# A change to a kernel

A Trainium2 kernel in raw Bass. Each change is traced through the code before it is run; then its result is given, and at the end why.

## The inputs

From the reference program:

~~~python
D_MODEL = 1024
BATCH = 1
SEQ = 512
DEPTH = 2
N_MIXERS = 2
N_MLA_LAYERS = (DEPTH + 1) // 2
N_DIFF_LAYERS = DEPTH // 2
MLA_NOPE = 128
MLA_ROPE = 64
MLA_V = 128
MLA_HEADS = D_MODEL // MLA_V
MLA_Q_LORA = 384
MLA_KV_LORA = 256
MLA_ROPE_THETA = 10000.0
DIFF_HEAD_DIM = 64
DIFF_HEADS = D_MODEL // (2 * DIFF_HEAD_DIM)
DIFF_ROT_DIM = DIFF_HEAD_DIM // 4
ROPE_THETA = 500000.0
D_FF = 4 * D_MODEL
Q_BLOCK = 128
DEEPNORM_ALPHA = (2 * DEPTH) ** 0.25
DEEPNORM_BETA = (8 * DEPTH) ** -0.25
LN_EPS = 1e-5
RMS_EPS = 1e-6
CHUNK = 64
FOX_HEADS = 8
FOX_HEAD_DIM = D_MODEL // FOX_HEADS
RET_HEADS = 4
RET_QK_DIM = D_MODEL // RET_HEADS
RET_V_DIM = 2 * D_MODEL // RET_HEADS
D_FF_2 = -(-8 * D_MODEL // (3 * 256)) * 256
ROPE_BASE = 10000.0
EPS = 1e-6
N_FOX_LAYERS = (DEPTH + 1) // 2
N_RET_LAYERS = DEPTH // 2
_drawn_inputs = setup_inputs
def setup_inputs(seed=0):
    out = dict(first_inputs(seed))
    for name, value in second_inputs(seed + 1).items():
        if name != "x":
            out[name + "_2"] = value
    return out
def setup_inputs(seed=0):
    import zlib
    import numpy as np
    out = dict(_drawn_inputs(seed))
    spreads = {}
    factors = {'mla_q_norm': 8.0,
     'mla_kv_norm': 8.0,
     'diff_lambda_q2': 8.0,
     'diff_subln': 5.651,
     'final_norm_2': 23.687,
     'norm_ffn_2': 2.692,
     'norm_mix_2': 2.89}
    for name, (base, spread) in spreads.items():
        noise = np.random.default_rng([zlib.crc32(name.encode()), seed]).standard_normal(out[name].shape)
        drawn = base * np.exp(spread * noise) if base else spread * noise
        out[name] = __import__('jax').numpy.asarray(drawn.astype(out[name].dtype))
    for name, factor in factors.items():
        out[name] = (out[name] * factor).astype(out[name].dtype)
    return out
~~~

## The kernel

This version passes the check below. Parts that the changes do not touch are left out, as marked.

~~~python
import math
from contextlib import ExitStack
import concourse.bass as bass
import numpy as np
from concourse import mybir
F32 = mybir.dt.float32
F32R = mybir.dt.float32r
I32 = mybir.dt.int32
ACT = mybir.ActivationFunctionType
ALU = mybir.AluOpType
AX = mybir.AxisListType.X
P = 128
T = 512
TT = T // P
D = 1024
KC = D // P
PAIRS = 4
NOPE, ROPE, MV = 128, 64, 128
# ... lines 19 to 37 left out
for _name, _n in (("mla_q_norm", 3), ("mla_kv_norm", 2), ("diff_subln", 1)):
# ... lines 39 to 47 left out
PACKED = {q: P * (q * (q + 1) // 2) for q in range(TT)}
def score_tiles(t):
    tiles = []
    for bank, places in DIFF_SCORES if t == "diff" else PLAIN_SCORES:
# ... lines 52 to 101 left out
    bank = DRAIN_BANK[t][which][n]
    earlier = [y for y in DRAIN[t][:DRAIN[t].index((which, n))] if DRAIN_BANK[t][y[0]][y[1]] == bank]
# ... lines 104 to 111 left out
def values_bank(head):
    return 3 if head == HEADS - 1 else 7
# ... lines 114 to 129 left out
def along(i, counts):
    counts = list(counts)
    if i is None:
        assert len(counts) == 1
        return counts[0]
# ... lines 135 to 144 stand in the diff
        units.append((name, dmas))
    def done(name, *parts):
        blocks.extend((name, x) for x in parts)
    unit("kv"), done("kv", 0, 1)
    unit("pe", 3), done("pe", 0, 1)
# ... lines 150 to 156 stand in the diff
            done(f"mla.o{p - 1}", *range(KC))
    for which, n in DRAIN["mla"]:
        done(f"mla.o{PAIRS - 2 + which}", n)
    def last_two(names):
        for which, n in TAIL:
            done(names[which], n)
    def relu_mlp(t):
        for g in range(G1 + 1):
            if g < G1:
                unit(f"{t}.u{g}"), done(f"{t}.u{g}", 0, 1)
            if g:
                unit(f"{t}.d{g - 1}")
            if 0 < g < G1 - 1:
                done(f"{t}.d{g - 1}", *range(KC))
        last_two([f"{t}.d{G1 - 2}", f"{t}.d{G1 - 1}"])
    def pairs(t):
        last = PAIRS - 1
        for p in range(PAIRS):
            unit(f"{t}.q{p}"), unit(f"{t}.k{p}"), unit(f"{t}.v{p}")
            if p < last:
                done(f"{t}.q{p}", 0, 1), done(f"{t}.k{p}", 0, 1)
# ... lines 178 to 214 left out
    for half, tile in RET_TAIL:
# ... lines 216 to 223 left out
for (_name, _), _n in BLOCK.items():
    UNIT_DONE[_name] = max(_n, UNIT_DONE.get(_name, 0))
LANDED, _sum = [], [0, 0]
for _n, (_name, _dmas) in enumerate(UNITS):
    _sum[_n % 2] += 16 * _dmas
    LANDED.append(_sum[_n % 2])
HEADS = 2 * PAIRS
ONCE_PER_HEAD = {"q_in": HEADS, "k_in": HEADS, "o_hi": HEADS, "o_lo": HEADS, "row_rec": TT * HEADS, "values": HEADS,
                 "turned": 3 * HEADS, "turned_in": 3 * HEADS, "probs": TT * HEADS, "v_in": TT * PAIRS}
SHARED = [
    ("layernorm", ("ln0", "ln1", "ln2", "ln3"),
     {"mean": TT, "centered": TT, "sq": TT, "std": TT, "rstd": TT, "done": TT}),
# ... lines 236 to 242 left out
]
COUNTED = {f"{stage}_{event}": (f"{kind}_{event}", total * n)
# ... lines 245 to 252 stand in the diff
def slot(names):
    s = {INDEX[n] % 2 for n in names}
# ... lines 255 to 258 left out
def after(names, by=1):
# ... lines 260 to 263 left out
def memory(nc, ctx, dram):
# ... lines 265 to 268 left out
    def sem(name):
        name = COUNTED.get(name, (name, 0))[0]
# ... lines 271 to 273 left out
    def upto(name, n):
        return sem(name), n + COUNTED.get(name, (name, 0))[1]
    m.sem, m.upto = sem, upto
    m.bank = [ctx.enter_context(nc.psum_tensor(f"bank{n}", [P, 512], F32)) for n in range(8)]
# ... lines 278 to 291 left out
    def view(at, n, a=None):
        w = work[:, at:at + n]
# ... lines 294 to 300 stand in the diff
    m.k_pe_tmp = [m.turned[:, 512 * n:512 * n + 512] for n in range(2)]
    m.diff_tmp = [tok[:, 512 * n:512 * n + 512] for n in range(4)]
    m.sel = view(5376, 1024, 8)
    m.sel_r, m.c_rows = m.act_hi[:, 2:4, :].rearrange("p a (b n) -> p (a b) n", n=P), m.act_hi[:, 4, :]
    m.ry, m.rg, m.ra = view(2048, 2048, TT), view(4096, 2048, TT), view(6144, 1280)
    m.rv_hi, m.rv_lo = (r[:, :].rearrange("p (t d) -> p t d", t=TT) for r in (m.r_hi, m.r_lo))
    m.ra_hi, m.ra_lo = (a[:, 4:7, :].rearrange("p a b -> p (a b)") for a in (m.act_hi, m.act_lo))
    m.relu, m.square = view(0, 1024, 2), view(1024, 1024, 2)
    m.silu, m.prod = view(0, 1024, 2), view(1024, 1024, 2)
    m.squares, m.centered = view(4096, D), view(4096 + D, 2 * D, 2)
    m.rb_q = tok[:, 1536:2048]
    m.pos, m.ang, m.turns = view(6656, 512), view(7168, 512), view(7680, 512)
# ... lines 313 to 338 left out
    at = ROWS[name][0] + n
# ... lines 340 to 343 left out
def sp_program(m, sp):
    d, s = m.dram, m.sem
    def raw(names, at, width, kc=None):
        v = m.w_raw[:, slot(names), at:at + width]
        return v.rearrange("p (k n) -> p k n", k=kc) if kc else v
    def load(names, parts, i=None):
        if INDEX[names[0]] >= 2:
            sp.wait_ge(*m.upto("w_lo_ready", along(i, [QUARTERS * (INDEX[n] - 1) for n in names])))
        for dst, src in parts:
            sp.dma_start(dst, src).then_inc(s(f"w_landed{slot(names)}"), 16)
    def cols(w, first, n):
        return w.rearrange("(k p) n -> p k n", p=P)[:, :, bass.ds(first, n)]
    def rows(w, first, n, c0=0, c1=D):
# ... lines 357 to 361 left out
    sp.dma_start(m.consts[:, :], d["c_square"]).then_inc(s("consts_in"), 16)
# ... lines 363 to 366 left out
    load(["pe"], [(pe_cols[:, :, 0:64], cols(d["mla_w_dkv"][0], KVL, ROPE)),
                  (pe_cols[:, :, 64:128], cols(d["mla_w_dkv"][0], KVL, ROPE)),
                  (pe_cols[:, :, 128:256], cols(d["mla_w_dq"][0], 0, P))])
    for name, (at, n) in ROWS.items():
        v = d[name]
        v = v.rearrange("l (k p) -> (l k) p", p=P)
        sp.dma_start(m.rows[at:at + n, :], v).then_inc(s("rows_in"), 16)
# ... lines 374 to 380 left out
    def mla_pair(p):
        n = [f"mla.p{p}"]
# ... lines 383 to 389 stand in the diff
        sp.dma_start(m.lam_in[:, n, :], d[f"diff_lambda_{x}"].broadcast_to([P, 64])).then_inc(s("lam_in"), 16)
    sp.dma_start(m.wf[:, :, :], cols(d["fox_w_in_2"][0], 3 * D, 8)).then_inc(s("wf_in"), 16)
# ... lines 392 to 400 left out
    def relu_mlp(t, layer, beside):
# ... lines 402 to 406 left out
        with sp.Fori(0, G1 - 2) as i:
            gs = range(1, G1 - 1)
            wide([f"{t}.u{g + 1}" for g in gs], up, [256 * (g + 1) for g in gs], i)
            load([f"{t}.d{g}" for g in gs], [(raw([f"{t}.d{g}" for g in gs], 0, 2048, 2), rows(down, i * 2 + 2, 2))], i)
# ... lines 411 to 476 left out
        at = (lambda first, width: along(i, [first + width * h for h in hs]) if i is not None else first + width * hs[0])
# ... lines 478 to 485 left out
        for half in range(2):
# ... lines 487 to 502 left out
    last = TT - 1
# ... lines 504 to 533 left out
    mm = m.nc.tensor.matmul
# ... lines 535 to 538 left out
        last = mm(out, lo, x[0][:, k, :], start=False, stop=k == kc - 1)
    last.then_inc(m.sem("blocks_done"), 1)
def pe_tokens(m, out, w, x, kc, t, n=256, c0=0, begin=True, end=True):
    mm = m.nc.tensor.matmul
# ... lines 543 to 546 left out
        last = mm(out, lo, w[0][:, k, c0:c0 + n], start=False, stop=end and k == kc - 1)
    return last
def pe_first_blocks(m, pe, t, blocks):
    mm = m.nc.tensor.matmul
# ... lines 551 to 567 left out
def pe_input_turn(m, pe, t, made, source, half, between=None):
# ... lines 569 to 581 left out
def pe_input_blocks(m, pe, t, unit, half, banks, chunks=range(KC)):
    s, b, mm = m.sem, m.bank, m.nc.tensor.matmul
# ... lines 584 to 594 left out
    if not half:
        pe.wait_ge(*m.upto("w_hi_ready", INDEX[unit] + 1))
# ... lines 597 to 614 left out
def pe_input(m, pe, t, made, source, added, count, unit, turned=False, beside=None, between=None):
    for half in range(2):
# ... lines 617 to 623 left out
    s, mm = m.sem, m.nc.tensor.matmul
# ... lines 625 to 627 left out
        at, w = 2 * ((groups - 2 + which) % 2), weight(m, [names[which]], 2048, 2)
# ... lines 629 to 658 left out
        last = m.nc.tensor.matmul(out[:, t:t + 1], m.sq[:, chunk, t * P:(t + 1) * P], m.ones[:, 0:1], start=True, stop=True)
    return last
def pe_start(m, pe):
# ... lines 662 to 678 left out
    nc.tensor.transpose(b[7][:, 0:NROWS], m.rows[0:NROWS, :], m.ident[0:NROWS, 0:NROWS]).then_inc(s("cols_turned"), 1)
# ... lines 680 to 693 left out
def pe_turn(m, pe, t, head):
    s, b, nc = m.sem, m.bank, m.nc
    pe.wait_ge(*m.upto(f"{t}_probs", TT * head + TT))
    for kbs in ((0,), (1, 3), (2,)):
        for kb in kbs:
            bank, at = TURN_AT[kb]
            for q in range(kb, TT):
                src = m.probs[:, PACKED[q] + kb * P:PACKED[q] + kb * P + P]
                last = nc.tensor.transpose(b[bank][:, at + (q - kb) * P:at + (q - kb) * P + P], src, m.ident)
        last.then_inc(s(f"{t}_turned"), 1)
def pe_values(m, pe, t, head, out):
    s, mm = m.sem, m.nc.tensor.matmul
    j = head % 2
    if t == "diff":
        pe.wait_ge(*m.upto("diff_turned_in", 3 * head + 3))
        for q in range(TT):
            for kb in range(q + 1):
                at = TURNED[kb] + (q - kb) * P
                last = mm(out[:, q * P:(q + 1) * P], m.turned[:, at:at + P], m.v[:, kb, j * P:(j + 1) * P], start=kb == 0, stop=kb == q)
        last.then_inc(s("diff_values"), 1)
        return
    for n, kb in enumerate((0, 1, 3, 2)):
        pe.wait_ge(*m.upto(f"{t}_turned_in", 3 * head + (1, 2, 2, 3)[n]))
        w = T - kb * P
        last = mm(out[:, kb * P:T], m.v[:, kb, j * P:(j + 1) * P], m.turned[:, TURNED[kb]:TURNED[kb] + w],
                  start=n == 0, stop=n == 3, skip_group_check=True)
    last.then_inc(s(f"{t}_values"), 1)
def pe_scores(m, pe, t, head):
    s, b, mm = m.sem, m.bank, m.nc.tensor.matmul
    p, j = head // 2, head % 2
# ... lines 724 to 733 stand in the diff
    if head:
        pe.wait_ge(*m.upto(f"{t}_turned_in", 3 * head))
    if t == "diff":
        places = {(q, n): (bank, at) for q, n, bank, at, _ in score_tiles("diff")}
        for q, n in DIFF_ISSUE:
            bank, at = places[q, n]
            w, half = (q + 1) * P, slice(64 * n, 64 * n + 64)
            if (q, n) == (1, 1):
                pe.wait_ge(*m.upto("diff_map0", TT * head + 1))
# ... lines 743 to 760 stand in the diff
    banks, at = output_banks(t, p), output_slot(p)
    for n in ns:
        out, cols = b[banks[n % len(banks)]][:, :], slice(512 * (n % 2), 512 * (n % 2) + 512)
# ... lines 764 to 772 left out
def pe_pairs(m, pe, t, before_q=None, beside=None):
    s, b, mm = m.sem, m.bank, m.nc.tensor.matmul
    h = (m.h_hi, m.h_lo)
    q_lat, kv_lat = (m.act_hi[:, 2:5, :], m.act_lo[:, 2:5, :]), (m.act_hi[:, 0:2, :], m.act_lo[:, 0:2, :])
    def wait(event, n):
        pe.wait_ge(*m.upto(f"{t}_{event}", n))
    def output_added(p, bank):
        banks = output_banks(t, p)
        wait("acc", KC * p + max(n for n in range(KC) if banks[n % len(banks)] == bank) + 1)
    def unit(x, p):
        return [f"mla.p{p}" if t == "mla" else f"{t}.{x}{p}"]
    def parts(x, p):
        sl = slot(unit(x, p))
        at, n, k = (0, 1152, 3) if x == "q" else (1152, 1024, 2)
        return tuple(w[:, sl, at:at + n].rearrange("p (k n) -> p k n", k=k) for w in (m.w_hi, m.w_lo))
    def queries(p, j):
        if j == 0:
            pe_weights(m, pe, unit("q", p))
        if t == "mla" and p < 2:
            if p and j:
                wait("q_in", 2)
            pe_features(m, b[query_bank(t, p, j)][:, :], parts("q", p), j * NOPE, q_lat, 3)
            return
        if p and j == 0:
            wait("v_in", TT * p), wait("k_in", 2 * p)
            if p > 1:
                output_added(p - 2, 5)
                if t == "mla":
                    output_added(p - 2, 6)
        elif p > 1 and t != "mla":
            output_added(p - 2, 6)
        elif p and t == "mla":
            wait("q_in", 2 * p + 1)
        out = b[query_bank(t, p, j)][:, :]
        if t == "mla":
            pe_features(m, out, parts("q", p), j * NOPE, q_lat, 3)
        else:
            pe_features(m, out, weight(m, unit("q", p), 2048, KC), j * P, h, KC)
    def keys(p, j):
        out = b[key_bank(t, p, j)][:, :]
        if t == "mla":
            if p == 1 and j == 0:
                pe_weights(m, pe, unit("k", p))
                wait("k_in", 2)
            elif p == PAIRS - 1 and j:
                wait("v_in", TT * p + 2)
            elif p and j:
                wait("k_in", 2 * p + 1)
            pe_features(m, out, parts("k", p), j * (NOPE + MV), kv_lat, 2)
            return
        if j == 0:
            pe_weights(m, pe, unit("k", p))
        if p:
            wait("q_in", 2 * p + j + 1)
        pe_features(m, out, weight(m, unit("k", p), 2048, KC), j * P, h, KC)
    def rotated_queries(p):
        if p:
            wait("q_in", 2 * p + (1 if p == 1 else 2))
        pe_features(m, b[rotated_bank(p)][:, :], parts("q", p), 2 * NOPE, q_lat, 3)
    def values(p, tile):
        out = b[value_bank(t, p, tile // 2)][:, 256 * (tile % 2):256 * (tile % 2) + 256]
        if t == "mla":
# ... lines 835 to 841 stand in the diff
                mm(out, hi, w[0][:, k], start=k == 0, stop=False)
                mm(out, hi, w[1][:, k], start=False, stop=False)
# ... lines 844 to 846 left out
        if tile == 0:
            pe_weights(m, pe, unit("v", p))
        if tile == 0 and p:
            wait("k_in", 2 * p + 1)
        elif tile == 2 and (p or t != "fox"):
            wait("k_in", 2 * p + 2 if p else 1)
        pe_tokens(m, out, weight(m, unit("v", p), 2048, KC), h, KC, tile).then_inc(s("blocks_done"), 1)
    def head_values(head):
        p = head // 2
        wait("v_in", TT * p + TT)
        if head == 0 and t == "mla":
            wait("k_in", 2)
        elif 0 < head < HEADS - 1:
            wait("o_lo", head)
# ... lines 861 to 869 left out
    def output(p, ns):
        if 0 in ns:
            pe_weights(m, pe, [f"{t}.o{p}"])
            wait("v_in", TT * min(p + 2, PAIRS))
            wait("o_lo", 2 * p + 2)
# ... lines 875 to 887 left out
    def block(which, n, heads=(0, 1)):
        p = PAIRS - 1
        if which == 0 and n == 0:
            pe_weights(m, pe, [f"{t}.o{p - 1}"])
            wait("v_in", TT * p + 2)
            wait("o_lo", 2 * p)
        if which == 0 and n == 1 and t == "mla":
            wait("v_in", TT * PAIRS)
        if which == 0 and n == 2 and t == "mla":
            wait("k_in", HEADS)
        if which == 1 and n == 0 and 0 in heads:
            pe_weights(m, pe, [f"{t}.o{p}"])
            wait("o_lo", 2 * p + 1)
        if which == 1 and 1 in heads:
            wait("o_lo", 2 * p + 2)
        freed = drain_freed(t, which, n)
        if 0 in heads and freed:
            wait("acc", freed)
        w, at = weight(m, [f"{t}.o{p - 1 + which}"], 2048, 2), output_slot(p - 1 + which)
# ... lines 907 to 914 left out
    def turn_input(first_after):
        wait("acc", drain_turned(t, first_after))
# ... lines 917 to 1001 left out
    def project_first():
        if t == "mla":
            pe_weights(m, pe, unit("k", 0))
# ... lines 1005 to 1007 left out
            pe.wait_ge(*m.upto("lat_sq", 5))
# ... lines 1009 to 1015 stand in the diff
        else:
# ... lines 1017 to 1019 left out
            if t == "fox":
                pe_input_blocks(m, pe, "fox", "fox.k0", 1, (2, 3))
# ... lines 1022 to 1030 left out
    def project_and_attend(p):
        a, c = 2 * p - 2, 2 * p - 1
        if t == "mla":
            if p == 1:
                queries(p, 0), queries(p, 1)
# ... lines 1036 to 1083 left out
    s, b, mm, nc = m.sem, m.bank, m.nc.tensor.matmul, m.nc
# ... lines 1085 to 1121 left out
        at = 2 * (gs[0] % 2)
# ... lines 1123 to 1152 left out
        at = 2 * (gs[0] % 2)
# ... lines 1154 to 1179 left out
    s, b, mm, nc = m.sem, m.bank, m.nc.tensor.matmul, m.nc
# ... lines 1181 to 1340 left out
def act_split(m, act, names, i=None):
# ... lines 1342 to 1346 left out
    m.nc.scalar.activation(m.w_hi[:, sl, 0:width], m.w_raw[:, sl, 0:width], ACT.Copy).then_inc(m.sem("w_hi_ready"), 1)
def act_rope(m, act, t, steps):
    s, run = m.sem, m.nc.scalar.activation
# ... lines 1350 to 1356 left out
def act_start(m, act):
    s, b, run = m.sem, m.bank, m.nc.scalar.activation
    act_split(m, act, ["kv"])
    for k in range(KC):
        act.wait_ge(*m.upto("x_turned", k + 1))
        run(m.h_hi[:, k, :], b[k][:, :], ACT.Copy).then_inc(s("mla_h_hi"), 1)
    act_split(m, act, ["pe"])
    act.wait_ge(*m.upto("cols_turned", 1))
    run(m.cols[:, :], b[7][:, 0:NROWS], ACT.Copy).then_inc(s("cols_in"), 1)
    act_rope(m, act, "mla", ROPE_STEPS)
    act_split(m, act, ["cq"])
    def latent(n, bank, name, part, gain, at):
# ... lines 1369 to 1371 left out
        run(m.act_hi[:, n, :], bank[:, :], ACT.Copy, scale=col(m, gain, at)).then_inc(s("lat_hi"), 1)
# ... lines 1373 to 1384 left out
def act_high(m, act, t, half):
    for j in range(4):
        act.wait_ge(*m.upto(f"{t}_h_turned", 4 * half + j + 1))
        m.nc.scalar.activation(m.h_hi[:, 2 * j:2 * j + 2, 256 * half:256 * half + 256],
                               m.bank[4 + j][:, :].rearrange("p (k t) -> p k t", k=2), ACT.Copy).then_inc(m.sem(f"{t}_h_hi"), 1)
def act_std(m, act, t, tile, eps, bias=0.0):
    s, run = m.sem, m.nc.scalar.activation
# ... lines 1392 to 1401 left out
            act_std(m, act, "fox", tile, 1)
# ... lines 1403 to 1425 left out
def act_pairs(m, act, t):
    s, b, run = m.sem, m.bank, m.nc.scalar.activation
# ... lines 1428 to 1434 left out
    def turned(head):
        for n, w in enumerate((512, 512, 256)):
            act.wait_ge(*m.upto(f"{t}_turned", 3 * head + n + 1))
            run(m.turned[:, 512 * n:512 * n + w], b[n][:, 0:w], ACT.Copy).then_inc(s(f"{t}_turned_in"), 1)
    def head_out(head):
        act.wait_ge(*m.upto(f"{t}_values", head + 1))
        out = b[values_bank(head)]
        if t == "diff":
            if head:
                act.wait_ge(*m.upto("diff_o_rstd", head))
            for q in range(TT):
                tile = slice(q * P, (q + 1) * P)
# ... lines 1447 to 1451 left out
        else:
            run(m.act_hi[:, output_slot(head // 2) + head % 2, :], out[:, :], ACT.Copy).then_inc(s(f"{t}_o_hi"), 1)
    def head_hi(head):
        if t == "diff":
            act.wait_ge(*m.upto("diff_o_turned", head + 1))
            run(m.act_hi[:, output_slot(head // 2) + head % 2, :], b[values_bank(head)][:, :], ACT.Copy, scale=m.lam[:, 6:7])\
                .then_inc(s("diff_o_hi"), 1)
    def values(p, half):
        names = [f"mla.p{p}" if t == "mla" else f"{t}.v{p}"]
        for tile in (2 * half, 2 * half + 1):
            part = tile | 1
            act.wait_ge(*m.upto("blocks_done", BLOCK[names[0], f"v{part}" if t == "mla" else part]))
            src = b[value_bank(t, p, half)][:, 256 * (tile % 2):256 * (tile % 2) + 256]
            scale = m.rcol[:, tile:tile + 1] if t == "mla" else 1.0
# ... lines 1466 to 1476 stand in the diff
            else:
                split("diff.v0"), split("diff.q1")
# ... lines 1479 to 1482 left out
            split(f"{t}.k1")
        exps(0)
    def project_and_attend(p):
        a, c = 2 * p - 2, 2 * p - 1
        if t == "mla":
            turned(a)
            split(f"mla.o{p - 1}")
            head_out(a)
# ... lines 1491 to 1496 stand in the diff
            if p > 1:
                split(f"{t}.k{p}")
            turned(a)
# ... lines 1500 to 1504 left out
            turned(c)
# ... lines 1506 to 1510 left out
    def last_rotary_pair():
        p = PAIRS - 1
        a, c = 2 * p, 2 * p + 1
        turned(a - 2)
        split(f"mla.o{p - 1}")
        head_out(a - 2)
# ... lines 1517 to 1522 stand in the diff
        split(f"mla.o{p}")
        turned(a)
        head_out(a)
        exps(c)
        turned(c)
        head_out(c)
    def last_pair():
        p = PAIRS - 1
        a, c = 2 * p, 2 * p + 1
        turned(a - 2)
# ... lines 1533 to 1536 left out
        turned(a - 1)
# ... lines 1538 to 1542 left out
        turned(a)
# ... lines 1544 to 1556 left out
def act_fox_gates(m, act, split_v, split_q):
    s, b, run = m.sem, m.bank, m.nc.scalar.activation
    split_v()
    act.wait_ge(*m.upto("fox_rows", 1))
    run(m.tmp[0:8, 0, :], b[4][0:8, :], ACT.Copy).then_inc(s("fox_rows_in"), 1)
# ... lines 1562 to 1565 left out
    run(e, e, ACT.Exp, scale=-1.0).then_inc(s("fox_gate_steps"), 1)
# ... lines 1567 to 1569 left out
def act_fox_sums(m, act):
    s, run = m.sem, m.nc.scalar.activation
    act.wait_ge(*m.upto("fox_c_turned", 1))
    act.wait_ge(*m.upto("fox_c_clear", 1))
    run(m.c_rows[0:8, :], m.bank[0][0:8, :], ACT.Copy, scale=-1.0).then_inc(s("fox_c_high"), 1)
    act.wait_ge(*m.upto("sel_in", 16))
    run(m.sel_r[:, :, :], m.sel[:, :, :], ACT.Copy).then_inc(s("fox_sel"), 1)
def act_relu_mlp(m, act, t):
    s, b, run = m.sem, m.bank, m.nc.scalar.activation
# ... lines 1579 to 1596 left out
    if t == "ffn0":
        act.wait_ge(*m.upto("mla_pe_in", PAIRS))
# ... lines 1599 to 1605 left out
def act_swiglu(m, act, t):
    s, b, run = m.sem, m.bank, m.nc.scalar.activation
# ... lines 1608 to 1615 left out
    def up(gs, i=None):
        act_split(m, act, after([f"{t}.u{g}" for g in gs]), i)
        for j in range(2):
# ... lines 1619 to 1621 left out
            run(m.act_hi[:, 2 * (gs[0] % 2) + j, :], m.prod[:, j, :], ACT.Copy).then_inc(s(f"{t}_a_hi"), 1)
# ... lines 1623 to 1631 left out
def act_retention(m, act):
    s, b, run = m.sem, m.bank, m.nc.scalar.activation
    def step(i, hs, project, attend, write=True):
# ... lines 1635 to 1638 left out
        def decays_high():
            for n, (at, w) in enumerate(RA_PARTS):
                left_before("decayed", TT, RA_READY[n])
                run(m.ra_hi[:, at:at + w], m.ra[:, at:at + w], ACT.Copy).then_inc(s("ret_ra_hi"), 1)
# ... lines 1643 to 1658 left out
        if attend:
            for c in range(4):
# ... lines 1661 to 1663 left out
                run(m.act_hi[:, c if project else RET_SLOTS[c], :], b[2 + c][:, :], ACT.Copy).then_inc(s("ret_o_hi"), 1)
# ... lines 1665 to 1687 left out
def act_end(m, act):
    s, run, complete = m.sem, m.nc.scalar.activation, tiles_complete(G2)
# ... lines 1690 to 1692 left out
    last = TT - 1
# ... lines 1694 to 1703 left out
    run(m.x[:, last, 0:512], m.x[:, last, 0:512], ACT.Copy, scale=m.x_rstd[:, row]).then_inc(s("out_scaled"), 1)
def act_program(m, act):
# ... lines 1706 to 1711 left out
    run = m.nc.scalar.activation
# ... lines 1713 to 1718 left out
    run(m.wf_hi[:, :, :], m.wf[:, :, :], ACT.Copy).then_inc(s("fox_wf_hi"), 1)
# ... lines 1720 to 1729 left out
def dve_rope(m, dve, t, n_in):
# ... lines 1731 to 1733 left out
    def done(ins):
        ins.then_inc(s(f"{t}_rope_steps"), 1)
        step[0] += 1
        if step[0] < ROPE_STEPS:
            dve.wait_ge(*m.upto(f"{t}_rope_steps", step[0]))
    dve.wait_ge(*m.upto("pos_in", 16 * n_in))
    dve.wait_ge(*m.upto("consts_in", 16))
    done(v.tensor_copy(m.ang, m.pos.bitcast(I32)))
    done(v.tensor_scalar(m.ang, m.ang, m.rope_cols[:, c:c + 1], None, ALU.mult))
    done(v.tensor_scalar(m.turns, m.ang, 1 / (2 * math.pi), ROUND, ALU.mult, ALU.add))
    done(v.tensor_scalar(m.turns, m.turns, -ROUND, None, ALU.add))
    for part in TWO_PI:
        done(v.scalar_tensor_tensor(out=m.ang, in0=m.turns, scalar=-part, in1=m.ang, op0=ALU.mult, op1=ALU.add))
    done(v.tensor_scalar(m.ang, m.ang, -3.1415925, 3.1415925, ALU.max, ALU.min))
def dve_start(m, dve):
    s, b, v = m.sem, m.bank, m.nc.vector
# ... lines 1750 to 1757 stand in the diff
    dve_rope(m, dve, "mla", 1)
    def latent(n, bank, gain, at):
# ... lines 1760 to 1767 left out
    add_squares(0)
    dve.wait_ge(*m.upto("blocks_done", BLOCK["pe", 0]))
# ... lines 1770 to 1783 stand in the diff
    v.reciprocal(m.rcol[:, 0:TT], m.std[:, 0:TT]).then_inc(s("lat_rcol"), 1)
    latent(3, b[4], "mla_q_norm", 1)
# ... lines 1786 to 1788 left out
    tile, half = (n % TT, n // TT) if t == "ret" else (n // 2, n % 2)
    return m.x[:, tile, 512 * half:512 * half + 512]
def dve_add_block(m, dve, t, n, bank, names, part, i, steps, first, sums=False, before=None):
# ... lines 1792 to 1799 left out
    elif first and t in POST_NORMED:
# ... lines 1801 to 1809 left out
def dve_rms_tile(m, dve, t, tile, out, rows):
# ... lines 1811 to 1814 left out
    if tile == 0:
        dve.wait_ge(*m.upto("gain_in", 16 * rows))
# ... lines 1817 to 1820 left out
def dve_layernorm(m, dve, add, added, complete, t, rows, to):
    s, v = m.sem, m.nc.vector
    def center(tile):
        add(tile)
        dve.wait_ge(*m.upto(added, complete[tile]))
        at = slice(2 * tile, 2 * tile + 1), slice(2 * tile + 1, 2 * tile + 2)
# ... lines 1827 to 1829 left out
        if tile == 0:
            dve.wait_ge(*m.upto("ln_rows_in", 32 * rows))
# ... lines 1832 to 1842 left out
            dve_rms_tile(m, dve, "fox", tile, m.normed[:, tile % 2, :], 1)
# ... lines 1844 to 1847 left out
def dve_rms(m, dve, add, t, rows):
    def scale(tile):
        dve_rms_tile(m, dve, t, tile, m.normed[:, tile % 2, :], rows)
# ... lines 1851 to 1860 left out
def dve_pairs(m, dve, t, end):
    s, b, v = m.sem, m.bank, m.nc.vector
    maps = 2 if t == "diff" else 1
    def maxima(head):
        for nth, (q, n, bank, at, _) in enumerate(score_tiles(t)):
            w, row = (q + 1) * P, slice(maps * q + n, maps * q + n + 1)
            if t == "diff":
                for a_map in range(2):
# ... lines 1869 to 1875 stand in the diff
        for nth in nths:
            q, exps = query_tiles(t)[nth]
            dve.wait_ge(*m.upto(f"{t}_exps", TT * maps * head + exps))
            rec, out = m.row_rec[:, q:q + 1], m.probs[:, PACKED[q]:PACKED[q] + (q + 1) * P]
            v.reciprocal(rec, m.row_sum[:, maps * q + maps - 1:maps * q + maps]).then_inc(s(f"{t}_row_rec"), 1)
            dve.wait_ge(*m.upto(f"{t}_row_rec", TT * head + nth + 1))
            if t == "diff":
                ratio = m.row_rec[:, TT + q:TT + q + 1]
                v.scalar_tensor_tensor(out=ratio, in0=rec, scalar=m.lam[:, 5:6], in1=m.row_sum[:, 2 * q:2 * q + 1], op0=ALU.mult, op1=ALU.mult)\
                    .then_inc(s("diff_ratio"), 1)
                dve.wait_ge(*m.upto("diff_ratio", TT * head + nth + 1))
                v.scalar_tensor_tensor(out=out, in0=m.probs2[:, PACKED[q]:PACKED[q] + (q + 1) * P], scalar=ratio, in1=out, op0=ALU.mult, op1=ALU.add)\
                    .then_inc(s("diff_probs"), 1)
                if nth == TT - 1:
                    first = m.row_sum[:, :].rearrange("p (q n) -> p q n", n=2)[:, :, 0]
                    v.scalar_tensor_tensor(out=m.o_eps[:, head % 2, :], in0=first, scalar=RMS_EPS, in1=first, op0=ALU.mult, op1=ALU.mult)\
# ... lines 1892 to 1897 stand in the diff
        bank = b[(query_bank if x == "q" else key_bank)(t, p, j)]
        out = m.q if x == "q" else m.k
        if p and j:
# ... lines 1901 to 1908 stand in the diff
            swapped, turned = (m.diff_tmp[2 * (x == "k") + e] for e in range(2))
            if n:
                dve.wait_ge(*m.upto(f"diff_{x}_in", n))
            steps = f"diff_{x}_steps"
            v.scalar_tensor_tensor(out=turned, in0=bank[:, :], scalar=scale, in1=m.rope_cos[:, :],
                                   op0=ALU.mult, op1=ALU.mult).then_inc(s(steps), 1)
            v.stream_shuffle(swapped, bank[:, :], ROT_SWAP).then_inc(s(steps), 1)
            dve.wait_ge(*m.upto(steps, 3 * n + 2))
            v.scalar_tensor_tensor(out=swapped, in0=swapped, scalar=scale, in1=m.rope_sin[:, :], op0=ALU.mult, op1=ALU.mult).then_inc(s(steps), 1)
            dve.wait_ge(*m.upto(steps, 3 * n + 3))
            v.tensor_tensor(out[:, j, :], turned, swapped, ALU.add).then_inc(s(f"diff_{x}_in"), 1)
        elif t == "fox":
            v.tensor_scalar(out[:, j, :], bank[:, :], FOX_SCALE if x == "q" else 1.0, None, ALU.mult).then_inc(s(f"fox_{x}_in"), 1)
        else:
            rows = m.rb_q if x == "q" else m.rb[:, :]
# ... lines 1924 to 1950 stand in the diff
    def head_norm(head):
        dve.wait_ge(*m.upto("diff_o_std", TT * head + TT))
# ... lines 1953 to 1960 left out
    def head_low(head):
        dve.wait_ge(*m.upto(f"{t}_o_hi", head + 1))
        at, out = output_slot(head // 2) + head % 2, b[values_bank(head)]
        if t == "diff":
            v.scalar_tensor_tensor(out=m.act_lo[:, at, :], in0=out[:, :], scalar=m.lam[:, 6:7], in1=m.act_hi[:, at, :].bitcast(F32),
                                   op0=ALU.mult, op1=ALU.subtract).then_inc(s("diff_o_lo"), 1)
        else:
            v.tensor_tensor(m.act_lo[:, at, :], out[:, :], m.act_hi[:, at, :].bitcast(F32), ALU.subtract).then_inc(s(f"{t}_o_lo"), 1)
    def added(p, n, sums=False):
        banks = output_banks(t, p)
        dve_add_block(m, dve, t, n, b[banks[n % len(banks)]], [f"{t}.o{p}"], n, None, [p], p == 0, sums)
    def project_first():
# ... lines 1973 to 1979 stand in the diff
            take("q", 0, 0), take("q", 0, 1), take("k", 0, 0), take("k", 0, 1)
        maxima(0)
        if t == "mla":
            normalize(0), take("q", 1, 0), take("k", 1, 0)
        else:
            normalize(0)
    def project_and_attend(p):
        a, c = 2 * p - 2, 2 * p - 1
        if t != "mla" or p > 1:
            take("q", p, 0)
        if t == "mla":
            if p > 1:
# ... lines 1992 to 2000 stand in the diff
        else:
            maxima(c), take("q", p, 1), head_norm(a), take("k", p, 0), normalize(c), take("k", p, 1)
            head_low(a), head_norm(c), head_low(c)
        maxima(c + 1)
        for n in range(KC):
            added(p - 1, n)
            if n in NORMALIZED_AFTER[t][p - 1]:
                normalize(c + 1, [NORMALIZED_AFTER[t][p - 1].index(n)])
    def drained(which, n):
        before = DRAIN_COUNT[t][0, n] if which and n not in SUMMED[t] else KC * (PAIRS - 3) + n + 1
        dve_add_block(m, dve, t, n, b[DRAIN_BANK[t][which][n]], [f"{t}.o{PAIRS - 2 + which}"], n, None, None, False,
                      which == 1 and t in POST_NORMED, before)
    def last_rotary_pair():
# ... lines 2014 to 2020 stand in the diff
        drained(0, 4), drained(0, 5), head_low(c)
        end(by_tile(ROW_ADDS, lambda n: drained(1, n)), drain_complete(t))
    def last_pair():
        p = PAIRS - 1
        a, c = 2 * p, 2 * p + 1
        take("q", p, 0)
        if t == "diff":
            maxima(a - 1), head_norm(a - 2), normalize(a - 1), take("k", p, 0), head_low(a - 2), take("q", p, 1)
            maxima(a), head_norm(a - 1), normalize(a), take("k", p, 1), head_low(a - 1), maxima(c)
        else:
            head_low(a - 2), maxima(a - 1), normalize(a - 1), take("k", p, 0), take("q", p, 1)
            head_low(a - 1), maxima(a), normalize(a), take("k", p, 1), maxima(c)
        normalize(c), drained(0, 0)
        if t == "diff":
            drained(0, 1), head_norm(a), head_norm(c), drained(0, 2), head_low(a), drained(0, 3), head_low(c), drained(0, 4)
        else:
            head_low(a), drained(0, 1), drained(0, 2), head_low(c), drained(0, 3)
# ... lines 2038 to 2045 left out
def dve_fox_gates(m, dve, take):
    s, b, v = m.sem, m.bank, m.nc.vector
    v.tensor_scalar(m.c_rows[:, :], m.mask[:, :], 0.0, None, ALU.mult).then_inc(s("fox_c_clear"), 1)
# ... lines 2049 to 2121 left out
        at = 2 * (gs[0] % 2)
# ... lines 2123 to 2144 left out
def dve_retention(m, dve, end):
    s, b, v = m.sem, m.bank, m.nc.vector
    def step(i, hs, project, attend, write=True):
        def left_before(sem, per, more):
            dve.wait_ge(*m.upto(f"ret_{sem}", along(i, [per * (x - 1) + more for x in hs])))
        def take(x):
            out, scale = (m.q, 1.0) if x == "q" else (m.k, RET_SCALE)
            t = m.ret_tmp
            steps = s(f"ret_{x}_steps")
            def before(n):
                dve.wait_ge(steps, along(i, [3 * h + n for h in hs]))
            if x == "k":
                dve.wait_ge(*m.upto("ret_q_roped", along(i, [h + 1 for h in hs])))
            elif hs[0]:
                dve.wait_ge(*m.upto("ret_k_roped", along(i, hs)))
            for j in range(2):
                dve.wait_ge(*m.upto("blocks_done", block_done(i, [f"ret.{x}{h}" for h in hs], j)))
                bank = b[2 + j] if hs[0] == 0 and x == "k" else b[j]
                v.scalar_tensor_tensor(out=t[j], in0=bank[:, :], scalar=scale, in1=m.ret_cos, op0=ALU.mult, op1=ALU.mult).then_inc(steps, 1)
                v.scalar_tensor_tensor(out=t[2 + j], in0=bank[:, :], scalar=scale, in1=m.ret_sin, op0=ALU.mult, op1=ALU.mult)\
                    .then_inc(s(f"ret_{x}_in"), 1)
            dve.wait_ge(*m.upto(f"ret_{x}_in", along(i, [2 * h + 2 for h in hs])))
            before(2)
            v.tensor_tensor(out[:, 0, :], t[0], t[3], ALU.subtract).then_inc(steps, 1)
            v.tensor_tensor(out[:, 1, :], t[2], t[1], ALU.add).then_inc(s(f"ret_{x}_roped"), 1)
            before(3)
# ... lines 2171 to 2236 left out
        done = [0]
# ... lines 2238 to 2249 left out
    last = TT - 1
# ... lines 2251 to 2303 left out
def constants():
    at = np.arange(P)
    c = {"c_square": np.zeros((P, 6 * P + 4), np.float32)}
    c["c_square"][:, 0:P] = np.eye(P)
    c["c_square"][:, 4 * P:5 * P] = np.where(at[None, :] > at[:, None], MASKED, 0.0)
    c["c_square"][:, 5 * P:6 * P] = at[:, None] <= at[None, :]
# ... lines 2310 to 2316 stand in the diff
    for part in (0, 32):
        c["c_sel"][part:part + 8] = np.eye(8, dtype=np.float32)[:, :, None]
    key, query = at[:, None], np.arange(T)[None, :]
    decay = [np.where(key // 64 <= query // 64, (1.0 - 2.0 ** (-5.0 - h)) ** np.abs(query - key), 0.0) for h in range(RH)]
    inv = (10000.0 ** (-np.arange(P) / P)).astype(np.float32)
    ang = np.arange(T, dtype=np.float32)[None, :] * inv[:, None]
    c["c_decay"] = np.concatenate(decay, axis=1).astype(np.float32)
    c["c_angles"] = np.concatenate([np.cos(ang), np.sin(ang)], axis=1).astype(np.float32)
# ... lines 2325 to 2329 left out
def kernel(**inputs):
# ... lines 2331 to 2334 left out
    given = {name: np.ascontiguousarray(inputs[name]) for name in _INS}
# ... lines 2336 to 2342 left out
~~~

## The check

Each version is built for the chip and then run in the instruction-level simulator with its race detector on. The run must end, and the outputs must be finite and agree with the reference within bounds. A version can fail by a data race, a semaphore race, a deadlock, NaN or inf, wrong values, a read of memory that it has not written, or a refusal by the build. The simulator fills memory that was never written with NaN and refuses most reads of bytes that still belong to an earlier tile.

## Change 1, to the kernel above

~~~diff
--- before.py
+++ after.py
@@ -135,10 +135,13 @@
     step = counts[1] - counts[0]
     assert counts == [counts[0] + step * n for n in range(len(counts))] and counts[0] > 0
     return i * step + counts[0] if step else counts[0]
-MLA_ORDER = [("k0", "k1", "pe", "q0", "q1", "v0", "v1", "v2", "v3"),
+MLA_ORDER = [("k0", "k1", "q0", "pe", "q1", "v0", "v1", "v2", "v3"),
              ("k0", "q0", "q1", "k1", "pe", "v0", "v1", "v2", "v3"),
              ("q0", "k0", "q1", "k1", "pe", "v0", "v1", "v2", "v3"),
              ("q0", "k0", "q1", "v0", "pe", "v1", "v2", "v3", "k1")]
+ROT_ISSUE = ((0, 0), (1, 1), (3, 0), (2, 1))
+ROT_ROWS = {q: rows for q, rows in ROT_ISSUE}
+ROT_READY = {0: 1, 1: 1, 2: 2, 3: 2}
 def plan():
     units, blocks = [], []
     def unit(name, dmas=1):
@@ -150,7 +153,7 @@
     unit("cq"), done("cq", 0, 1)
     for p in range(PAIRS + 1):
         if p < PAIRS:
-            unit(f"mla.p{p}", 7), done(f"mla.p{p}", *MLA_ORDER[p])
+            unit(f"mla.p{p}", 5), done(f"mla.p{p}", *MLA_ORDER[p])
         if p:
             unit(f"mla.o{p - 1}")
         if 0 < p < PAIRS - 1:
@@ -245,8 +248,6 @@
            for kind, stages, events in SHARED for n, stage in enumerate(stages) for event, total in events.items()}
 for _n, _stage in enumerate(("mla", "diff", "fox")):
     COUNTED[f"{_stage}_acc"] = ("softmax_acc", sum(list(ACC.values())[:_n]))
-for _stage, _n in (("mla", 0), ("fox", 1)):
-    COUNTED[f"{_stage}_scores"] = ("softmax_scores", _n * TT * HEADS)
 for _event in ("neg_max", "exps"):
     for _stage, _n in (("mla", 0), ("diff", 1), ("fox", 3)):
         COUNTED[f"{_stage}_{_event}"] = (f"softmax_{_event}", _n * TT * HEADS)
@@ -294,7 +295,7 @@
         return w if a is None else w.rearrange("p (a b) -> p a b", a=a)
     m.rows = view(0, P)
     m.q, m.k, m.v = view(0, 1024, 2), view(1024, 1024, 2), view(2048, 1024, TT)
-    m.q_pe, m.k_pe = view(3072, 512), (view(3584, 512), view(5376, 512))
+    m.q_pe, m.q_pe_swap, m.k_pe = view(3072, 512), view(5376, 512), view(3584, 512)
     m.probs, m.probs2, m.turned = view(4096, 1280), view(5376, 1280), view(6656, 1280)
     m.tmp = view(3072, 1024, 2)
     m.rot_tmp = [tok[:, 512 * n:512 * n + 512] for n in range(2)]
@@ -383,7 +384,7 @@
         uq = raw(n, 0, 1152, 3)
         parts = [(uq[:, :, at:at + width], cols(d["mla_w_uq"][0], p * 2 * (NOPE + ROPE) + first, width)) for at, first, width in
                  [(0, 0, NOPE), (NOPE, NOPE + ROPE, NOPE)] +
-                 [(2 * NOPE + 64 * half + 32 * j, NOPE + (NOPE + ROPE) * j + 32 * half, 32) for half in range(2) for j in range(2)]]
+                 [(2 * NOPE + ROPE * j, NOPE + (NOPE + ROPE) * j, ROPE) for j in range(2)]]
         load(n, parts + [(raw(n, 1152, 1024, 2), cols(d["mla_w_ukv"][0], p * 512, 512))])
     mla_pair(0)
     for n, x in enumerate(("q1", "k1", "q2", "k2")):
@@ -724,10 +725,6 @@
     first = 2 if head == 0 and t != "mla" else head + 1
     pe.wait_ge(*m.upto(f"{t}_q_in", first))
     pe.wait_ge(*m.upto(f"{t}_k_in", first))
-    if t == "mla":
-        pe.wait_ge(*m.upto("mla_pe_in", p + 1))
-        if head == 0:
-            pe.wait_ge(*m.upto("k_pe_in", 4))
     if t == "fox" and head == 0:
         pe.wait_ge(*m.upto("fox_c_low", 1))
         pe.wait_ge(*m.upto("fox_sel", 1))
@@ -743,18 +740,25 @@
             mm(b[bank][:, at:at + w], m.q[half, j, q * P:(q + 1) * P], m.k[half, j, 0:w], start=True, stop=True)\
                 .then_inc(s(f"diff_map{n}"), 1)
         return
-    for q in range(TT):
+    for q in (0, 2, 3, 1) if t == "mla" and head == 0 else range(TT):
         w = (q + 1) * P
         tile = slice(q * P, (q + 1) * P)
         out = b[q][:, 0:w]
         if t == "mla" and head == 0:
-            pe.wait_ge(*m.upto("lat_rows", 2) if q < 2 else m.upto("mla_v_in", 2 * q - 2))
+            pe.wait_ge(*(m.upto("lat_rows", 2), m.upto("mla_pe_steps", 5), m.upto("mla_v_in", 2), m.upto("mla_v_in", 4))[q])
         mm(out, m.q[:, j, tile], m.k[:, j, 0:w], start=True, stop=False)
-        if t == "mla":
-            last = mm(out, m.q_pe[:, tile], m.k_pe[j][:, 0:w], start=False, stop=True)
-        else:
-            last = mm(out, m.sel_r[:, head, :], m.c_rows[:, 0:w], start=False, stop=True)
-        last.then_inc(s(f"{t}_scores"), 1)
+        if t == "fox":
+            mm(out, m.sel_r[:, head, :], m.c_rows[:, 0:w], start=False, stop=True).then_inc(s("fox_scores"), 1)
+    if t == "mla":
+        if head == 0:
+            pe.wait_ge(*m.upto("k_pe_in", 2))
+        pe.wait_ge(*m.upto("mla_pe_in", p + 1))
+        pe.wait_ge(*m.upto("mla_pe_swapped", 2 * p + j + 1))
+        for q, side in ROT_ISSUE:
+            rows, w = slice(64 * side, 64 * side + 64), (q + 1) * P
+            pe_side = m.q_pe if side == j else m.q_pe_swap
+            mm(b[q][:, 0:w], pe_side[rows, q * P:(q + 1) * P], m.k_pe[rows, 0:w], start=False, stop=True)\
+                .then_inc(s(f"mla_scores{side}"), 1)
 def pe_output(m, pe, t, p, ns, heads=(0, 1)):
     s, b, mm = m.sem, m.bank, m.nc.tensor.matmul
     w = weight(m, [f"{t}.o{p}"], 2048, 2)
@@ -835,7 +839,7 @@
             if p and tile == 0:
                 wait("k_in", 2 * p + (1 if p == PAIRS - 1 else 2))
             elif p and tile == 2:
-                wait("pe_steps", 3 * p + 3)
+                wait("pe_steps", 5 * p + 5)
             w = tuple(a.rearrange("p k (j n) -> p k j n", j=2)[:, :, :, NOPE:NOPE + MV] for a in parts("k", p))
             for k in range(2):
                 hi, lo = (a[:, k, tile * P:(tile + 1) * P] for a in kv_lat)
@@ -1009,7 +1013,7 @@
             pe_sums(m, b[0], 4, False, True).then_inc(s("lat_sums"), 1)
             keys(0, 1)
             pe.wait_ge(*m.upto("lat_lo", 5))
-            rotated_queries(0), queries(0, 0), queries(0, 1)
+            queries(0, 0), rotated_queries(0), queries(0, 1)
             for tile in range(TT):
                 values(0, tile)
             keys(1, 0)
@@ -1466,11 +1470,17 @@
             run(m.v[:, tile, :], src, ACT.Copy, scale=scale).then_inc(s(f"{t}_v_in"), 1)
     def split(name):
         act_split(m, act, [name])
+    def swap_sides(p):
+        act.wait_ge(*m.upto("mla_pe_in", p + 1))
+        for j in range(2):
+            src, dst = slice(64 * j, 64 * j + 64), slice(64 - 64 * j, 128 - 64 * j)
+            run(m.q_pe_swap[dst, :], m.q_pe[src, :], ACT.Copy).then_inc(s("mla_pe_swapped"), 1)
     def project_first():
         if t == "mla":
             split("mla.p1")
             act.wait_ge(*m.upto("lat_rcol", 1))
             values(0, 0), values(0, 1)
+            swap_sides(0)
         else:
             if t == "fox":
                 act_fox_gates(m, act, lambda: split("fox.v0"), lambda: split("fox.q1"))
@@ -1491,6 +1501,7 @@
             exps(c)
             turned(c)
             head_out(c)
+            swap_sides(p)
             values(p, 0), values(p, 1)
             split(f"mla.p{p + 1}")
         else:
@@ -1517,6 +1528,7 @@
         exps(a - 1)
         turned(a - 1)
         head_out(a - 1)
+        swap_sides(p)
         values(p, 0)
         exps(a)
         values(p, 1)
@@ -1750,8 +1762,6 @@
     v.memset(m.ones[:, :], 1.0).then_inc(s("set_up"), 1)
     for n, value in enumerate((LN_EPS, RMS_EPS, math.pi / 2)):
         v.memset(m.eps[:, n:n + 1], value).then_inc(s("set_up"), 1)
-    for j in range(2):
-        v.memset(m.k_pe[j], 0.0).then_inc(s("pe_clear"), 1)
     for k in range(KC):
         dve.wait_ge(*m.upto("mla_h_hi", k + 1))
         v.tensor_tensor(m.h_lo[:, k, :], b[k][:, :], m.h_hi[:, k, :].bitcast(F32), ALU.subtract).then_inc(s("mla_h_lo"), 1)
@@ -1770,14 +1780,11 @@
     dve.wait_ge(*m.upto("mla_rope_made", 2))
     turned, crossed = m.k_pe_tmp
     v.tensor_tensor(turned[0:64, :], b[2][0:64, :], m.rope_cos[0:64, :], ALU.mult).then_inc(s("k_pe_steps"), 1)
-    for src, dst in ((slice(96, 128), slice(0, 32)), (slice(0, 32), slice(32, 64))):
+    for src, dst in ((slice(32, 64), slice(0, 32)), (slice(0, 32), slice(32, 64))):
         v.tensor_tensor(crossed[dst, :], b[2][src, :], m.rope_sin[src, :], ALU.mult).then_inc(s("k_pe_steps"), 1)
     dve.wait_ge(*m.upto("k_pe_steps", 3))
-    dve.wait_ge(*m.upto("pe_clear", 2))
-    for j in range(2):
-        for half in range(2):
-            src, dst = slice(32 * half, 32 * half + 32), slice(64 * half + 32 * j, 64 * half + 32 * j + 32)
-            v.tensor_tensor(m.k_pe[j][dst, :], turned[src, :], crossed[src, :], ALU.add).then_inc(s("k_pe_in"), 1)
+    for side in range(2):
+        v.tensor_tensor(m.k_pe[64 * side:64 * side + 64, :], turned[0:64, :], crossed[0:64, :], ALU.add).then_inc(s("k_pe_in"), 1)
     latent(2, b[3], "mla_q_norm", 0)
     dve.wait_ge(*m.upto("lat_std", 2))
     v.reciprocal(m.rb[:, :], m.rb[:, :]).then_inc(s("lat_rows"), 1)
@@ -1869,7 +1876,10 @@
                     if DIFF_READY[bank][a_map]:
                         dve.wait_ge(*m.upto(f"diff_map{a_map}", TT * head + DIFF_READY[bank][a_map]))
             else:
-                dve.wait_ge(*m.upto(f"{t}_scores", TT * head + q + 1))
+                if t == "mla":
+                    dve.wait_ge(*m.upto(f"mla_scores{ROT_ROWS[q]}", 2 * head + ROT_READY[q]))
+                else:
+                    dve.wait_ge(*m.upto("fox_scores", TT * head + q + 1))
             v.tensor_tensor_reduce((m.probs, m.probs2)[n][:, PACKED[q]:PACKED[q] + w], b[bank][:, at:at + w], m.mask[:, T - w:T], -1.0, -MASKED,
                                    ALU.add, ALU.min, m.neg_max[:, row]).then_inc(s(f"{t}_neg_max"), 1)
     def normalize(head, nths=range(TT)):
@@ -1892,6 +1902,9 @@
                         .then_inc(s("diff_o_eps"), 1)
             else:
                 v.tensor_scalar(out, out, rec, None, ALU.mult).then_inc(s(f"{t}_probs"), 1)
+    def scored(p):
+        for side in range(2):
+            dve.wait_ge(*m.upto(f"mla_scores{side}", 4 * p))
     def take(x, p, j):
         name = f"mla.p{p}" if t == "mla" else f"{t}.{x}{p}"
         dve.wait_ge(*m.upto("blocks_done", BLOCK[name, f"{x}{j}" if t == "mla" else j]))
@@ -1901,8 +1914,10 @@
             if t == "diff":
                 for a_map in range(2):
                     dve.wait_ge(*m.upto(f"diff_map{a_map}", TT * 2 * p))
+            elif t == "mla":
+                scored(p)
             else:
-                dve.wait_ge(*m.upto(f"{t}_scores", TT * 2 * p))
+                dve.wait_ge(*m.upto("fox_scores", TT * 2 * p))
         n = 2 * p + j
         if t == "diff":
             scale = DIFF_SCALE if x == "q" else 1.0
@@ -1924,27 +1939,30 @@
             scale = 1.0 if x == "k" else MLA_SCALE
             v.scalar_tensor_tensor(out=out[:, j, :], in0=bank[:, :], scalar=scale, in1=rows, op0=ALU.mult, op1=ALU.mult)\
                 .then_inc(s(f"{t}_{x}_in"), 1)
-    def take_rotated(p):
+    def rotate(p):
         bank, (turned, crossed) = b[rotated_bank(p)][:, :], m.rot_tmp
         dve.wait_ge(*m.upto("blocks_done", BLOCK[f"mla.p{p}", "pe"]))
         if p:
             dve.wait_ge(*m.upto("mla_pe_in", p))
-            dve.wait_ge(*m.upto("mla_scores", TT * 2 * p))
         else:
-            dve.wait_ge(*m.upto("k_pe_in", 4))
+            dve.wait_ge(*m.upto("k_pe_in", 2))
             dve.wait_ge(*m.upto("rope_scaled", 2))
         v.tensor_tensor(turned, bank, m.rope_cos[:, :], ALU.mult).then_inc(s("mla_pe_steps"), 1)
-        for half in range(2):
-            src, dst = slice(64 * half, 64 * half + 64), slice(64 - 64 * half, 128 - 64 * half)
+        for at, to in ((0, 32), (32, 0), (64, 96), (96, 64)):
+            src, dst = slice(at, at + 32), slice(to, to + 32)
             v.tensor_tensor(crossed[dst, :], b[rotated_bank(p)][src, :], m.rope_sin[src, :], ALU.mult).then_inc(s("mla_pe_steps"), 1)
-        dve.wait_ge(*m.upto("mla_pe_steps", 3 * p + 3))
+    def join_rotated(p):
+        turned, crossed = m.rot_tmp
+        dve.wait_ge(*m.upto("mla_pe_steps", 5 * p + 5))
+        if p:
+            scored(p)
         v.tensor_tensor(m.q_pe, turned, crossed, ALU.add).then_inc(s("mla_pe_in"), 1)
     def rows_of_queries():
         dve.wait_ge(*m.upto("lat_std", 3))
         v.reciprocal(m.rb_q, m.rb_q).then_inc(s("lat_rows"), 1)
     def rope_of_queries():
         dve.wait_ge(*m.upto("lat_rows", 2))
-        dve.wait_ge(*m.upto("k_pe_in", 4))
+        dve.wait_ge(*m.upto("k_pe_in", 2))
         for table in (m.rope_cos, m.rope_sin):
             v.scalar_tensor_tensor(out=table[:, :], in0=table[:, :], scalar=MLA_SCALE, in1=m.rb_q, op0=ALU.mult, op1=ALU.mult)\
                 .then_inc(s("rope_scaled"), 1)
@@ -1973,7 +1991,7 @@
         if t == "mla":
             dve.wait_ge(*m.upto("lat_rows", 1))
             take("k", 0, 0), rows_of_queries(), take("k", 0, 1), rope_of_queries()
-            take_rotated(0), take("q", 0, 0), take("q", 0, 1)
+            take("q", 0, 0), rotate(0), join_rotated(0), take("q", 0, 1)
         elif t == "fox":
             dve_fox_gates(m, dve, take)
         else:
@@ -1992,9 +2010,9 @@
                 take("k", p, 0)
             maxima(c)
             if p == 1:
-                take("k", p, 1), normalize(c), take_rotated(p), head_low(a), take("q", p, 1)
+                take("k", p, 1), normalize(c), rotate(p), head_low(a), take("q", p, 1), join_rotated(p)
             else:
-                head_low(a), take("q", p, 1), normalize(c), take("k", p, 1), take_rotated(p)
+                head_low(a), take("q", p, 1), normalize(c), take("k", p, 1), rotate(p), join_rotated(p)
             head_low(c)
         elif t == "fox":
             head_low(a), maxima(c), take("q", p, 1), take("k", p, 0), normalize(c), take("k", p, 1), head_low(c)
@@ -2014,7 +2032,7 @@
         p = PAIRS - 1
         a, c = 2 * p, 2 * p + 1
         take("q", p, 0), take("k", p, 0)
-        maxima(a - 1), take("q", p, 1), normalize(a - 1), take_rotated(p), head_low(a - 2), head_low(a - 1)
+        maxima(a - 1), take("q", p, 1), normalize(a - 1), rotate(p), head_low(a - 2), join_rotated(p), head_low(a - 1)
         maxima(a), normalize(a), take("k", p, 1)
         drained(0, 0), drained(0, 1), drained(0, 2), head_low(a)
         maxima(c), normalize(c, [0, 1, 2]), drained(0, 3), normalize(c, [3])
@@ -2310,7 +2328,7 @@
     mla = 10000.0 ** (-np.arange(0, ROPE, 2) / ROPE)
     rot = 500000.0 ** (-np.arange(0, 16, 2) / 16)
     c["c_square"][:, 6 * P] = mla[at % 32]
-    c["c_square"][:, 6 * P + 1] = np.where(at < 64, 1.0, -1.0)
+    c["c_square"][:, 6 * P + 1] = np.where(at % 64 < 32, 1.0, -1.0)
     c["c_square"][:, 6 * P + 2] = np.where(at % 64 < 16, rot[at % 8], 0.0)
     c["c_square"][:, 6 * P + 3] = np.where(at % 64 < 8, -1.0, 1.0)
     c["c_sel"] = np.zeros((P, 8, P), np.float32)
~~~

### Trace

1. The hunks, in order.
- `MLA_ORDER[0]` puts `q0` before `pe`. New tables `ROT_ISSUE`, `ROT_ROWS` and `ROT_READY`.
- `unit(f"mla.p{p}", 7)` becomes 5 DMAs.
- The `COUNTED` entries for `mla_scores` and `fox_scores` go.
- `k_pe` becomes one view at 3584. `q_pe_swap` takes 5376, formerly `k_pe[1]`.
- `mla_pair` loads the rotary columns 64 wide per head.
- `pe_scores`: the initial waits on `mla_pe_in` and `k_pe_in` move behind the four main products. Rotary products are split by row half, with `mla_scores0/1`.
- `values` waits `pe_steps` 5p+5. `project_first` on PE swaps two calls.
- ACT gains `swap_sides` in three places.
- DVE: the `k_pe` memsets go and the key rotation changes. `maxima` and `take` use the new semaphores, and `take_rotated` splits into `rotate` and `join_rotated`.
- The sign column of `c_square` changes.

2. DMA count. `parts` has 2 entries for NOPE and 2 for `ROPE * j`, and the `ukv` entry makes 5. `LANDED` adds 16·5 = 80. Destinations are columns 256–319 and 320–383 of the 384, all filled. The count closes.

3. Rotation values. Rows 0–63 of the rotated bank now hold head 0 (first half 0–31, second half 32–63), and rows 64–127 hold head 1. The sign is +1 where `at % 64 < 32`, else −1. For `(0, 32)`, crossed[32:64] = x1·sin. For `(32, 0)`, crossed[0:32] = −x2·sin. The sum gives x1cos−x2sin and x2cos+x1sin. Pairs (64,96) and (96,64) do the same for head 1. For keys, the source rows 32–63 carry −sin and rows 0–31 carry +sin, which agrees. Angles use `at % 32`, so rows 32–63 repeat rows 0–31. The values are right.

4. Is all of `k_pe` written without the memsets? `side` 0 writes rows 0–63 and `side` 1 writes 64–127, with two increments of `k_pe_in`. Every wait on it now names 2: `rotate`, `rope_of_queries` and `pe_scores`. The removed `pe_clear` wait guarded only those memsets. Both SBUF inputs of the add start at partition 0, and the PSUM and SBUF inputs of the crossed products start in the same quadrant. The Trainium skill's VectorE page describes its hang for two SBUF tensor inputs starting in different quadrants, which does not occur here.

5. Does the swapped operand hold the right head? `swap_sides` j=0 copies rows 0–63 to 64–127, and j=1 copies 64–127 to 0–63. In the product, `side == j` reads `q_pe` rows of head j. Otherwise `q_pe_swap[rows of side]` holds head 1−side = j. For head 0, q=1 and side 1 need the first copy, and the wait is `2 * p + j + 1` = 1. For head 1, side 0 needs the second copy, and the wait is 2. For pair 3 the waits are 7 and 8. Each side of `k_pe` holds the same 64 rows, so the dot product is complete. All four q appear once in `ROT_ISSUE`.

6. Score semaphores. Per head, `mla_scores0` rises for q=0 then q=3, and `mla_scores1` for q=1 then q=2. Head 0: q=0 waits side 0 ≥1, q=1 side 1 ≥1, q=2 side 1 ≥2, q=3 side 0 ≥2. Head 7 adds 14, ending at 16. `scored(p)` asks 4p: two heads by two. Each semaphore has one row half as its setter, so no cross-tile increment order is assumed. `fox_scores` is now a semaphore of its own, counted from zero; both printed users name it.

7. Do row halves collide in PSUM? The Trainium skill's PSUM page says different row tiles may not access one bank at once. Sides 0 and 1 go to banks 0, 1, 3, 2: always different banks. The preceding main product into each bank uses all 128 rows, so it shares its rows with either half; the TensorE page states that matmuls start and complete in program order. Each bank's accumulation group opens with `start=True` and is alone in its bank, so no bits are cleared underneath.

8. Head 0 main products now run before `mla_pe_in`. Could they overwrite an unread bank? Order is 0, 2, 3, 1. Bank 0 waits `lat_rows` 2, bank 2 `mla_v_in` 2, bank 3 `mla_v_in` 4, and bank 1 `mla_pe_steps` 5, the end of `rotate(0)`'s reads. The bank of q(0,0) is covered by `q_in` 1. The keys were taken earlier on the same DVE queue, and q(0,1) was not waited for before either. The definition of `rotated_bank` is left out; the wait on bank 1 fits bank 1.

9. Later pairs: head 2 waits `q_in` 3, `k_in` 3 and `turned_in` 6, none of which proves `rotate(1)` finished. `values(1, 2)` waits `pe_steps` 10, and `rotated_queries(1)` waits `q_in` 3, so that bank is the one from which q(1,0) was taken while scores held banks 0–3. It is therefore outside the score banks. The PE call order in the left-out lines 1036 onward cannot be checked further.

10. Overwrites of `q_pe` and `q_pe_swap`. `join_rotated(p)` waits `scored(p)`. Those scores waited `mla_pe_swapped` 2p, so ACT's reads of the old `q_pe` are finished. ACT writes `q_pe_swap` after `mla_pe_in` p+1, which follows `scored(p)`, so PE's reads of the old swap are finished. `rot_tmp`: `rotate(p)` waits `mla_pe_in` p, and `head_low` or `take` in between for MLA do not write `rot_tmp`. At 5376, `probs2`, `sel` and `centered` belong to later stages, and `k_pe[1]` held that range before.

11. Can the ACT wait deadlock? Pair 1: DVE runs `rotate(1)`, `head_low(0)`, `take q(1,1)`, `join`, then `head_low(1)`. ACT runs `head_out(0)`, `exps(1)`, `turned(1)`, `head_out(1)`, `swap_sides(1)`. `head_low(0)` needs only `head_out(0)`, and values of head 1 need `o_lo` 1 from it. Nothing before `join` needs ACT's swap. Pair 2: `head_low(2)`, then `join`, then `head_low(3)`, the same. Last pair: `head_low(4)` before `join`, and `head_low(5)` after. `maxima(6)` needs the swap, which ACT runs before `values(3, 0)` and `exps(6)`. No cycle shows.

12. First-pair order: PE issues `queries(0,0)`, `rotated_queries(0)`, `queries(0,1)`, which matches `q0`, `pe`, `q1`, and DVE takes them in that order. The `blocks_done` counts agree.

13. Weighing: the riskiest new access is the main score products ahead of `mla_pe_in`, closed for head 0 by the wait on `mla_pe_steps` 5 and for later pairs by the `values` wait of 5p+5, as far as bank maps can be inferred. No fault followed from the printed lines. The forecast is a pass, with the left-out bank maps as the remaining risk.

Verdict before the run: it passes the check (chance of passing: 77 in 100).

### Result

The version passed the check.

## Why change 1 passed

A near version failed with a data race:

~~~text
PsumBankConflict: PSUM bank conflict (core 0): PE WRITE(bank1) and the earlier DVE READ(bank1) both use PSUM bank 1, partitions 0-31, and nothing orders them: the earlier instruction is DVE instruction #42 and engine PE is only synchronized with DVE instructions through #40.
Prior Instruction I-12299 : DVE TensorTensor out=[dt.float32@tokbuf_set+131584:[[4096, 32], [1, 512]]] in=[dt.float32@bank1_set:[[512, 32], [1, 512]], dt.float32@rope_sin_set:[[512, 32], [1, 512]]] op=AluOpType.mult  update:S[mla_pe_steps]++1
[cut]
~~~

From that version to this one:

~~~diff
--- before.py
+++ after.py
@@ -741,10 +741,10 @@
                 .then_inc(s(f"diff_map{n}"), 1)
         return
-    for q in range(TT):
+    for q in (0, 2, 3, 1) if t == "mla" and head == 0 else range(TT):
         w = (q + 1) * P
         tile = slice(q * P, (q + 1) * P)
         out = b[q][:, 0:w]
         if t == "mla" and head == 0:
-            pe.wait_ge(*m.upto("lat_rows", 2) if q < 2 else m.upto("mla_v_in", 2 * q - 2))
+            pe.wait_ge(*(m.upto("lat_rows", 2), m.upto("mla_pe_steps", 5), m.upto("mla_v_in", 2), m.upto("mla_v_in", 4))[q])
         mm(out, m.q[:, j, tile], m.k[:, j, 0:w], start=True, stop=False)
         if t == "fox":
@@ -1479,7 +1479,7 @@
         if t == "mla":
             split("mla.p1")
-            swap_sides(0)
             act.wait_ge(*m.upto("lat_rcol", 1))
             values(0, 0), values(0, 1)
+            swap_sides(0)
         else:
             if t == "fox":
~~~

The place most easily broken is head 0 of the first pair. The change moves the wait on `mla_pe_in` behind the main products, so nothing at the head of `pe_scores` orders PE after DVE's reads of the rotated bank. The printed order also puts `rotate(0)` after `take("q", 0, 0)`, so `q_in` 1 does not cover it.

In the near version the q=1 product into bank 1 had, besides `q_in` 1 and `k_in` 1 at the head of `pe_scores`, only the wait for `lat_rows` 2; DVE raises all three before `rotate(0)`. The message names a PE write to bank 1 against DVE #42, a read of bank 1 with `rope_sin` that raises `mla_pe_steps`. Its partitions 0-31 in and its output match the `crossed` products of `rotate`. PE was synchronized only through #40.

The passing version gives bank 1 the wait `m.upto("mla_pe_steps", 5)`: one `turned` product and four `crossed` products, all of `rotate(0)`'s reads of that bank. It also issues bank 1 last. Before the change, `mla_pe_in` at the head of `pe_scores` protected it, since `take_rotated` raised it after those reads.

The rule is the PSUM page's: two engines on one bank and quadrant must be ordered. The message applies it. The moved `swap_sides(0)` is not what the message reports.

On a chip. No chip run of this version is shown, and a pass in the simulator leaves that open.

The trace in hindsight. Step 8 decided it: bank 1 waits for `mla_pe_steps` 5, the end of the reads in `rotate(0)`. The bank's identity was inferred there because `rotated_bank` is left out; the near version's message confirms bank 1.

Step 6 holds: its 14 is the `2 * head` that head 7 adds to the thresholds of head 0, so the last wait asks for 16, which eight heads with two increments per side reach.

Step 9 rested on left-out lines: it placed the later rotated banks outside banks 0–3 by inference and left the PE call order open. The pass settles that doubt for the simulator, as it does the deadlock doubt of step 11.

To carry over. When a wait is moved below a matmul, list every PSUM bank that matmul writes and find, for each, a remaining wait that covers, directly or through another engine's waits, the last access by another engine; here, for bank 1, that is all five products of `rotate`.
